# A change to a kernel

A Trainium2 kernel in raw Bass. Each change is traced through the code before it is run; then its result is given, and at the end why.

## The inputs

From the reference program:

~~~python
D_MODEL = 1024
BATCH = 1
SEQ = 256
DEPTH = 2
MEM_LEN = 256
HEAD_DIM = 64
ROPE_THETA = 10000.0
NORM_EPS = 1e-6
BLOCK = 128
SWA_HEADS = 8
SWA_KV_HEADS = 2
SWA_WINDOW = 128
MLA_HEADS = 8
MLA_Q_RANK = 384
MLA_KV_RANK = 256
MLA_NOPE_DIM = 64
MLA_ROPE_DIM = 32
MLA_V_DIM = 64
A_Q = SWA_HEADS * HEAD_DIM
A_KV = SWA_KV_HEADS * HEAD_DIM
EVEN_IN = A_Q + 2 * A_KV + MLA_Q_RANK + MLA_KV_RANK + MLA_ROPE_DIM
EVEN_SPLITS = [A_Q, A_Q + A_KV, A_Q + 2 * A_KV, A_Q + 2 * A_KV + MLA_Q_RANK,
               A_Q + 2 * A_KV + MLA_Q_RANK + MLA_KV_RANK]
EVEN_OUT = SWA_HEADS * HEAD_DIM + MLA_HEADS * MLA_V_DIM
DIL_HEADS = D_MODEL // HEAD_DIM
DIL_PATTERNS = ((128, 1), (512, 4), (2048, 16))
X_HEADS = 4
X_HEAD_DIM = 128
FFN_HIDDEN = -(-8 * D_MODEL // (3 * 256)) * 256
GRID_W = 64
CTX_LEN = 256
EPS = 1e-6
POOL_WINDOWS = (2, 4, 8, 16)
POOL_GROUPS = 4
POOL_GROUP_DIM = D_MODEL // 16
POOL_WIDTH = POOL_GROUPS * POOL_GROUP_DIM
SGU_CHUNK = 128
SGU_HEADS = 4
NA_KH = 8
def setup_inputs(seed=0):
    out = dict(first_inputs(seed))
    for name, value in second_inputs(seed + 1).items():
        if name != "x":
            out[name + "_2"] = value
    return out
def setup_inputs(seed=0):
    import zlib
    import numpy as np
    out = dict(_drawn_inputs(seed))
    spreads = {}
    factors = {'l0_mix_norm': 8.0,
     'l0_sinks': 7.463,
     'l0_q_norm': 8.0,
     'l0_kv_norm': 8.0,
     'l0_x_norm': 8.0,
     'l0_mem_norm': 8.0,
     'l0_ffn_norm': 6.231,
     'l1_mix_norm': 8.0,
     'l1_x_norm': 8.0,
     'l1_mem_norm': 8.0,
     'l1_ffn_norm': 6.571,
     'ctx_2': 21.48,
     'pool_scale_2': 2.708,
     'na_rpb_2': 7.528,
     'c_ctx_2': 8.0}
    for name, (base, spread) in spreads.items():
        noise = np.random.default_rng([zlib.crc32(name.encode()), seed]).standard_normal(out[name].shape)
        drawn = base * np.exp(spread * noise) if base else spread * noise
        out[name] = jnp.asarray(drawn.astype(out[name].dtype))
    for name, factor in factors.items():
        out[name] = (out[name] * factor).astype(out[name].dtype)
    return out
~~~

## The kernel

This version passes the check below. Parts that the changes do not touch are left out, as marked.

~~~python
from contextlib import ExitStack
import numpy as np
import concourse.bass as bass
from concourse import mybir
F32 = mybir.dt.float32
F32R = mybir.dt.float32r
I32 = mybir.dt.int32
ACT = mybir.ActivationFunctionType
ALU = mybir.AluOpType
AX = mybir.AxisListType
P = 128
D = 1024
KD = D // P
S = 256
NB = S // P
NEG = -1.0e30
# ... lines 17 to 20 left out
BANK = 512
SLOT = 2048
NRAW = 2
NSPLIT = 2
# ... lines 25 to 31 stand in the diff
VEC_A = [("l0_mix_norm", 8), ("l0_x_norm", 8), ("l0_mem_norm", 8), ("l0_ffn_norm", 8),
         ("l1_mix_norm", 8), ("l1_x_norm", 8), ("l1_mem_norm", 8), ("l1_ffn_norm", 8),
# ... lines 34 to 40 left out
        for name, rows in vecs:
# ... lines 42 to 45 left out
def constants():
    c = np.zeros((P, NCONST), np.float32)
    def put(name, a):
        lo, hi = CONST_COLS[name]
        c[:, lo:hi] = a
# ... lines 51 to 71 left out
    put("window", np.tile(np.where(inside, 0.0, NEG), (2, 4)))
# ... lines 73 to 79 left out
    put("sin_axial", np.sin(ang))
    inv32 = (np.float32(10000.0) ** (-np.arange(0, 64, 2, dtype=np.float32) / np.float32(64))).astype(np.float32)
    put("freq64", np.tile(inv32, 4)[:, None])
    inv16 = (np.float32(10000.0) ** (-np.arange(0, 32, 2, dtype=np.float32) / np.float32(32))).astype(np.float32)
# ... lines 84 to 89 stand in the diff
    d = q - np.arange(S)[None, :]
    causal = np.where(d >= 0, 0.0, NEG)
    swa = np.where((d >= 0) & (d <= 127), 0.0, NEG)
    n = np.zeros((S, S))
    for window, dil in ((128, 1), (512, 4), (2048, 16)):
# ... lines 95 to 107 left out
def build(nc, A, out):
    vcol = vec_columns()
    ctx = ExitStack()
    with ctx:
        def sb(name, shape, dt=F32):
            return ctx.enter_context(nc.sbuf_tensor(name, shape, dt))
        def sem(name):
            return ctx.enter_context(nc.semaphore(name))
# ... lines 116 to 118 left out
        RAW = sb("raw", [P, NRAW, SLOT])
        WH = sb("w_high", [P, NSPLIT, SLOT], F32R)
        WL = sb("w_low", [P, NSPLIT, SLOT], F32R)
        WK = sb("work", [P, 6400])
        BIAS = sb("bias", [P, NB, NA_H, S])
        MASK = sb("mask", [P, 3 * BANK])
        CST = sb("cst", [P, NCONST])
        ROPE = sb("rope", [P, 4, S])
        SM = sb("scores", [P, 3, BANK])
        PT = sb("probs_t", [P, 2, BANK])
        RSTD = sb("rstd", [P, 2 * S])
        TMP = sb("tmp", [P, 2, BANK])
        VEC = sb("vec", [P, 256])
        MODC = sb("mod", [P, 96, 2])
        MGAIN = sb("mgain", [P, 2, KD, 2])
        SILC = sb("silc", [P, KD, 32])
        SINK = sb("sink", [P, 2, SWA_H])
        STAT = sb("stat", [P, 3, 8])
        EPSC = sb("eps", [P, 1])
        SCRATCH = sb("scratch", [P, 16])
        BN = sb("bn", [P, 4, 10])
        PSACC = [ctx.enter_context(nc.psum_tensor(f"acc{i}", [P, BANK], F32)) for i in range(4)]
        PSS = [ctx.enter_context(nc.psum_tensor(f"pss{i}", [P, BANK], F32)) for i in range(2)]
        PST = ctx.enter_context(nc.psum_tensor("pst", [P, BANK], F32))
        PSO = ctx.enter_context(nc.psum_tensor("pso", [P, BANK], F32))
        SKEW = nc.dram_tensor("skew", [2, 120, 64, 127], F32, kind="Internal").ap()
        def const(name, rows=P):
            lo, hi = CONST_COLS[name]
            return CST[0:rows, lo:hi]
        ident, ones = const("ident"), const("ones")
# ... lines 149 to 161 left out
            def __init__(self, high, low):
                self.high, self.low = high, low
# ... lines 164 to 188 left out
        sq1 = wk(4352, KD, S)
        sq_x = view(BIAS, 0, (KD, S))
        sq2 = wk(0, KD, 2 * S)
# ... lines 192 to 203 left out
        ot = hr(0, 8, S)
# ... lines 205 to 209 left out
        order = []
        def kp(w):
            return w.rearrange("(k p) n -> p k n", p=P)
        def part(src, base, n, at=0):
# ... lines 214 to 216 left out
        def full(w, cols=256):
# ... lines 218 to 220 left out
        mod_units = [(l, c) for l in range(2) for c in range(0, 6 * D, 256)]
        mod_used, ahead = [], []
        def modulation(n):
            for l, c in mod_units[len(mod_used):len(mod_used) + n]:
                unit(part(kp(A["w_mod_2"][l])[:, :, c:c + 256], 0, 256), split=False)
                mod_used.append(1)
        SWA_LOTS, DIL_LOTS = 2, 1
        MODS = 8
        FFN_CHUNKS = [(0, 8), (8, 8), (16, 6)]
        ffn_turns = [("in", 0), ("in", 1), ("out", 0), ("in", 2), ("out", 1), ("out", 2)]
        def ffn2_turns(T):
            n = FFN2 // P * T // 2048
            turns = [("in", 0)]
            for c in range(n):
                turns += ([("in", c + 1)] if c + 1 < n else []) + [("out", c)]
            return turns
# ... lines 237 to 247 left out
        for l in range(2):
# ... lines 249 to 256 left out
            for kind, c in ffn_turns:
                first, tiles = FFN_CHUNKS[c]
# ... lines 259 to 266 left out
        for l in range(2):
# ... lines 268 to 279 left out
            for kind, c in ffn2_turns(T):
# ... lines 281 to 286 left out
                else:
                    cols = SLOT // tiles
                    for m in range(0, D, cols):
                        unit(part(kp(A["w_ff2_2"][l])[:, tiles * c:tiles * (c + 1), m:m + cols], 0, cols))
                        if l == 0 and m == 0:
# ... lines 292 to 298 stand in the diff
        for i, u in enumerate(order):
            if u[0]:
# ... lines 301 to 307 left out
        slot_of, landed, total = {}, {}, [0] * NRAW
# ... lines 309 to 319 left out
        swa_tasks = [two_blocks(halves(q_t(4, S), h, 0, S), swa_k[64 * (h % 2):64 * (h % 2) + 64, h // 4, :],
                                64 ** -0.5, swa, [va[:, b, 64 * (h // 4):64 * (h // 4) + 64] for b in range(NB)],
                                ot.tiles(h // 2, h // 2 + 1), 64, h, sink=h) for h in range(SWA_H)]
        mla_tasks = [two_blocks(mq[0:96, h, :], mk[0:96, h, :], 96 ** -0.5, causal,
                                [mv[:, b, 64 * h:64 * h + 64] for b in range(NB)],
                                ot.tiles(4 + h // 2, 5 + h // 2), 64, h) for h in range(MLA_H)]
        dil_tasks = [two_blocks(halves(q_t(8, S), h, 0, S), halves(k_t(8, S), h, 0, S), 64 ** -0.5, dil,
# ... lines 327 to 331 left out
        def na_tasks(l):
            T = 2 * S if l == 0 else S
            q, k = q_t(4, T), k_t(4, 2 * S)
            tasks = [dict(q=[halves(q, h, P * b, P * b + P)],
# ... lines 336 to 349 left out
        w_full = [sem(f"w_full{i}") for i in range(NRAW)]
        w_high = sem("w_high_done")
# ... lines 352 to 357 stand in the diff
        bias_done = sem("bias_done")
        phase = sem("phase")
# ... lines 360 to 367 left out
        s_free = sem("s_free")
# ... lines 369 to 376 left out
        o_free = sem("o_free")
# ... lines 378 to 385 left out
        out_sem = sem("out_sem")
        split_free = {}
# ... lines 388 to 393 stand in the diff
            return [list(range(i, min(i + per, m))) for i in range(0, m, per)]
# ... lines 395 to 409 left out
        sin_axial, cos_axial = table(const, "sin_axial"), table(const, "cos_axial")
# ... lines 411 to 419 left out
        FIRST = 4
# ... lines 421 to 427 stand in the diff
                fence(pe, st)
            def take(kt, n, base=0):
                s = st["split"]
                assert order[st["unit"]][0]
# ... lines 432 to 439 left out
            def bank():
                g = st["acc"]
                st["acc"] += 1
                if g >= 4:
                    pe.wait_ge(acc_free[g % 4], g // 4)
                return PSACC[g % 4]
# ... lines 446 to 456 left out
            def arriving(groups, ready):
                kt = len(groups[0][0][1])
                for k in range(kt):
                    need(ready(k))
                    for outs in groups:
# ... lines 462 to 466 left out
                        if k == kt - 1:
                            ins.then_inc(acc_full, 1)
            def groups_of(groups, ready):
                if ready is None:
                    for g in groups:
                        for dst, triples in g(bank()):
                            ins = product(dst, triples)
                        ins.then_inc(acc_full, 1)
# ... lines 475 to 494 left out
            def project(n, src, T=S, ready=None, m=2, kt=KD):
                for i in range(n):
                    turned(grid(take(kt, m * P), kt, m * P), [P * j for j in range(m)], src, kt, T,
                           ready=ready if i == 0 else None)
                    used()
            def values(n, src=None, blocks=(0, 1), ready=None):
                for i in range(n):
# ... lines 502 to 532 stand in the diff
                    st["sq"] += 1
                    pe.wait_ge(sq_done, st["sq"])
                    ins = mm(b[:, 0:T], ones, sq[:, k, 0:T], start=k == 0, stop=k == nt - 1)
                ins.then_inc(acc_full, 1)
            def copied(g):
                pe.wait_ge(acc_free[g % 4], g // 4 + 1)
            def rotate(raw, rot, name, g):
                copied(g)
                for r in raw:
                    rotated.setdefault(name, []).append(st["acc"])
                    st["rope"] += 1
                    b = bank()
                    p0, n = r.start_partition(), r.shape[0]
                    for j in range(r.shape[1]):
                        ins = mm(b[p0:p0 + n, S * j:S * j + S], rot[p0:p0 + n, p0:p0 + n], r[:, j, :],
# ... lines 548 to 555 stand in the diff
                def scores(i):
                    t = tasks[i - first]
                    if i >= 2:
                        pe.wait_ge(s_free, i - 1)
# ... lines 560 to 577 left out
                def output(i):
                    t = tasks[i - first]
                    pe.wait_ge(t_copied, i + 1)
                    if st["lot"] > 0 and (i == first or tasks[i - first - 1]["dst"] is not None):
                        pe.wait_ge(o_free, st["lot"])
# ... lines 583 to 588 left out
                    if t["dst"] is not None:
                        st["lot"] += 1
                        st["store"] += 1
                scores(first)
                scores(first + 1)
# ... lines 594 to 603 stand in the diff
                output(last - 1)
                st["task"] = last
            def by_tile(T):
                base, per = st["store"], BANK // T
                st["store"] += -(-KD // per)
                return lambda k: base + k // per + 1
            def turn_in(src):
                for j in range(4):
# ... lines 612 to 616 left out
                    ins.then_inc(acc_full, 1)
# ... lines 618 to 623 left out
            nc.tensor.transpose(b[:, 128:244], raw_vec[0:116, 1, :], ident[0:116, 0:116]).then_inc(acc_full, 1)
# ... lines 625 to 631 left out
            for l in range(2):
# ... lines 633 to 636 left out
                if l == 0:
# ... lines 638 to 646 left out
                    product(b[0:96, S:2 * S], [((wh[:, k, 64:160], wl[:, k, 64:160]),
                                                (AT[:, 0, k, 0:S], AT[:, 1, k, 0:S])) for k in range(KD)])\
                        .then_inc(acc_full, 1)
# ... lines 650 to 666 left out
                    for t in range(NB):
                        c = slice(P * t, P * t + P)
                        b = bank()
                        product(b[:].rearrange("p (h d) -> p h d", h=8),
                                [((ckvn.high[:, k, c], ckvn.low[:, k, c]), (heads(wh, k), heads(wl, k)))
                                 for k in range(2)]).then_inc(acc_full, 1)
                    used()
                    attention(swa_tasks + mla_tasks, SWA_LOTS)
                else:
                    for i in range(9):
# ... lines 677 to 680 left out
                        if i:
                            rotate(dil_raw[i - 1:i], const("rot64"), "dil", st["acc"] - 2 - (i > 1))
# ... lines 683 to 690 stand in the diff
                values(2, blocks=(2, 3))
                project(2, at_pair, ready=by_tile(S))
                attention(x_tasks)
                project(2, ot, m=4, kt=4, ready=by_head_tile(4))
# ... lines 695 to 710 left out
            for l in range(2):
# ... lines 712 to 721 left out
                ins.then_inc(acc_full, 1)
# ... lines 723 to 741 left out
                for s in range(T // S):
# ... lines 743 to 751 left out
                    ins.then_inc(acc_full, 1)
# ... lines 753 to 773 left out
                project(4, at_pair, T, ready=ready)
                mean_square(sq2 if T == 2 * S else sq1, KD, T)
# ... lines 776 to 787 stand in the diff
                            project(1, at_pair, T, ready=ready)
                            ready = None
                            step()
                        st["store"] += tiles * T // BANK
                        done[c] = st["store"]
                    else:
                        need(done[c])
                        cols = SLOT // tiles
                        for m in range(D // cols):
# ... lines 797 to 804 stand in the diff
                for j in range(2):
                    b = bank()
                    for k in range(4):
                        ins = nc.tensor.transpose(b[:, P * k:P * k + P], out_t[:, 4 * j + k, P * t:P * t + P], ident)
                    ins.then_inc(acc_full, 1)
            assert st["unit"] == len(order)
        @block.gpsimd
        def _(pool):
# ... lines 813 to 815 left out
            nc.gpsimd.memset(SILC[:], 0.0).then_inc(pad_zero, 1)
            def skew():
                pool.wait_ge(o_full, st["task"])
# ... lines 819 to 824 left out
                for i in range(16):
                    pool.wait_ge(w_low, ffn_split[0] + 2 * i)
                    l, j = i // 8, i % 8
                    src = bass.AP(tensor=WK[:].tensor, offset=127 * l, ap=[[6400, 120], [0, 8], [1, 127]])
                    pool.dma_start(SKEW[l][:, 8 * j:8 * j + 8, :], src).then_inc(skew_w, 16)
            def rope(raw, cosv, name):
                for g, r in zip(rotated[name], raw):
                    pool.wait_ge(acc_full, g + 1)
# ... lines 833 to 835 left out
            def attention(tasks):
                for t in tasks:
                    i = st["task"]
                    pool.wait_ge(inv_done, i + 1)
                    p = SM[:, i % 3, 0:S]
                    nc.gpsimd.tensor_scalar(p, p, STAT[:, i % 3, 6:7], None, ALU.mult).then_inc(p_done, 1)
                    st["task"] += 1
            def bias(l):
                if l == 0:
                    pool.wait_ge(skew_w, 16 * 18)
                for r in range(4):
                    for i in range(4):
                        src = bass.AP(tensor=SKEW.tensor, offset=(l * 120 + i + 7 - r) * 64 * 127 + 63,
                                      ap=[[126, 64], [15 * 64 * 127, NA_H], [1, 64]])
                        dst = BIAS[64 * (r % 2):64 * (r % 2) + 64, r // 2, :, 64 * i:64 * i + 64]
                        pool.dma_start(dst, src).then_inc(bias_in, 16)
# ... lines 852 to 855 left out
                nc.gpsimd.tensor_tensor(flat, flat, every, ALU.add).then_inc(bias_done, 1)
# ... lines 857 to 865 left out
            for l in range(2):
                if l:
                    pool.wait_ge(s_free, st["task"])
                nc.gpsimd.memset(wpool, 0.0).then_inc(pad_zero, 1)
                bias(l)
                rope(na_raw(2 * S if l == 0 else S), cos_axial, f"na{l}")
                attention(na_tasks(l))
            go()
# ... lines 874 to 880 stand in the diff
                     TMP[:, 0, 0:S].bitcast(I32)),
# ... lines 882 to 888 left out
                act.dma_start(dst, src).then_inc(done, 16)
            def bank():
                g = st["acc"]
                st["acc"] += 1
                act.wait_ge(acc_full, g + 1)
                return PSACC[g % 4], acc_free[g % 4]
            def split(n=1):
                for _ in range(n):
                    s = st["split"]
                    if s >= len(split_ids):
                        return
                    st["split"] += 1
                    u = split_ids[s]
                    act.wait_ge(w_full[slot_of[u]], landed[u])
                    if s >= NSPLIT:
                        act.wait_ge(*split_free[s - NSPLIT])
                    nw = order[u][1]
                    nc.scalar.activation(WH[:, s % NSPLIT, 0:nw], RAW[:, slot_of[u], 0:nw], ACT.Copy)\
                        .then_inc(w_high, 1)
            def copy_out(dst, src=lambda b: b[:, 0:BANK]):
                b, free = bank()
                nc.scalar.activation(dst, src(b), ACT.Copy).then_inc(free, 1)
# ... lines 911 to 913 left out
            def squares(src, sq, nt, T, res=False):
                nc.scalar.activation(SCRATCH[:, st["roots"]:st["roots"] + 1], EPSC[:], ACT.Sqrt)
                st["roots"] += 1
                for k in range(nt):
                    if res:
# ... lines 919 to 933 stand in the diff
                        for k in range(KD * i // n, KD * (i + 1) // n):
                            nc.scalar.activation(sq[:, k, 0:T], XC[:, k, 0:T], ACT.Square).then_inc(sq_done, 1)
                st["acc"] += n
            def root(nt, T, at=0):
                b, free = bank()
                nc.scalar.activation(RSTD[:, at:at + T], b[:, 0:T], ACT.Sqrt, scale=1.0 / (nt * P),
                                     bias=EPSC[:]).then_inc(free, 1)
            def tmp_like(i, d):
                return view(TMP, BANK * (i % 2), tuple(d.shape[1:]))
            def highs(dsts, ready=None):
                for d in dsts:
# ... lines 945 to 951 left out
                    nc.scalar.activation(d.high, tmp_like(i, d.high), ACT.Copy).then_inc(high_done, 1)
            def shifted_highs(l, which, T):
                k = 0
                for d in chunks(at_pair.tokens(0, T), KD, T):
# ... lines 956 to 960 left out
                    for j in range(d.high.shape[1]):
                        for s in range(T // S):
                            c, m = slice(S * s, S * s + S), 48 * l + 24 * which + k
                            ins = nc.scalar.activation(d.high[:, j, c], t[:, j, c], ACT.Identity,
                                                       bias=MODC[:, m, s:s + 1])
                        k += 1
                    ins.then_inc(high_done, 1)
# ... lines 968 to 975 stand in the diff
                        act.wait_ge(o_full, j - 1)
                    nc.scalar.activation(PT[:, j % 2, :], PST[:], ACT.Copy).then_inc(t_copied, 1)
                def output(j):
                    d = tasks[j - first]["dst"]
                    if d is not None:
                        st["lot"] += 1
                        highs([d], ready=(o_free, st["lot"]))
                for t in tasks:
                    i = st["task"]
                    act.wait_ge(max_done, i + 1)
                    n = BANK // t["nq"]
                    for j in range(t["nq"]):
                        s = SM[:, i % 3, n * j:n * j + n]
                        ins = nc.scalar.activation(s, s, ACT.Exp, bias=STAT[:, i % 3, j:j + 1],
                                                   accum_out=STAT[:, i % 3, 4 + j:5 + j])
                    if t["sink"] is not None:
                        ins = nc.scalar.activation(STAT[:, i % 3, 2:4], STAT[:, i % 3, 0:2], ACT.Exp,
                                                   bias=SINK[:, 0, t["sink"]:t["sink"] + 1])
# ... lines 994 to 1010 stand in the diff
                    copy_out(dst[:, 2 * j:2 * j + 2, :], shape2)
            act.wait_ge(pad_zero, 2)
            b, free = bank()
            nc.scalar.activation(VEC[:, 0:117], b[:, 0:117], ACT.Copy)
            nc.scalar.activation(VEC[:, 128:244], b[:, 128:244], ACT.Copy).then_inc(free, 1)
# ... lines 1016 to 1025 left out
            for l in range(2):
# ... lines 1027 to 1031 left out
                if l == 0:
# ... lines 1033 to 1039 left out
                    b, free = bank()
                    nc.scalar.activation(va, b[:, 0:S].rearrange("p (a n) -> p a n", a=2), ACT.Copy)
                    nc.scalar.activation(kr[:, 0, :], b[64:96, S:2 * S], ACT.Copy).then_inc(free, 1)
# ... lines 1043 to 1068 left out
                        copy_out(mk[0:64, 2 * i:2 * i + 2, :], lambda b: shape2(b)[0:64])
                    st["acc"] += 5
# ... lines 1071 to 1077 stand in the diff
                        copy_out(dst, shape2)
                        split()
                        st["acc"] += i > 0
                    for i in range(4):
# ... lines 1082 to 1093 stand in the diff
                st["res"] = first + st["res"]
                squares(XC, sq1, KD, S, res=True)
# ... lines 1096 to 1114 left out
                for kind, c in ffn_turns:
                    tiles = FFN_CHUNKS[c][1]
                    if kind == "in":
                        for m in range(0, tiles, 2):
                            b, free = bank()
# ... lines 1120 to 1122 left out
                            nc.scalar.activation(SM[:, i % 2, :], b[:], ACT.Silu).then_inc(free, 1)
# ... lines 1124 to 1136 left out
            for l in range(2):
# ... lines 1138 to 1190 left out
                for b3 in range(3):
                    for m in range(KD):
                        b, free = bank()
# ... lines 1194 to 1197 left out
                        nc.scalar.activation(SM[:, i % 2, 0:T], b[:, 0:T], ACT.Sigmoid).then_inc(free, 1)
# ... lines 1199 to 1202 left out
                residual_squares(4, sq2 if T == 2 * S else sq1, T)
                root(KD, T)
# ... lines 1205 to 1213 stand in the diff
                                if m or c or n[0]:
                                    act.wait_ge(stored, st["store"])
                                nc.scalar.activation(SM[:, i % 2, :], b[:], ACT.Relu).then_inc(relu_done, 1)
                                st["sig"] += 1
# ... lines 1218 to 1232 stand in the diff
                for j in range(2):
                    copy_out(out_nat[:, b, BANK * j:BANK * j + BANK])
# ... lines 1235 to 1240 left out
        def _(dve):
# ... lines 1242 to 1250 left out
            def bank():
                g = st["acc"]
                st["acc"] += 1
                dve.wait_ge(acc_full, g + 1)
                return PSACC[g % 4], acc_free[g % 4]
            def own(free):
                dve.wait_ge(free, (st["acc"] - 1) // 4 + 1)
            def split(n=1):
                for _ in range(n):
                    s = st["split"]
                    if s >= len(split_ids):
                        return
                    st["split"] += 1
                    u = split_ids[s]
                    dve.wait_ge(w_high, s + 1)
                    nw = order[u][1]
                    V.tensor_tensor(WL[:, s % NSPLIT, 0:nw], RAW[:, slot_of[u], 0:nw],
                                    WH[:, s % NSPLIT, 0:nw].bitcast(F32), ALU.subtract).then_inc(w_low, 1)
                    raw_free[u] = (w_low, s + 1)
# ... lines 1270 to 1339 left out
            def memory(l, lo=0, hi=4):
                gain = vcol[f"l{l}_mem_norm"]
                for n, d in list(enumerate(mem_chunks()))[lo:hi]:
                    i = room()
                    t = tmp_like(i, d.high)
                    for j in range(2):
                        k = 2 * n + j
                        ins = V.tensor_scalar(t[:, j, :], memn[:, k, :], VEC[:, gain + k:gain + k + 1], None, ALU.mult)
# ... lines 1348 to 1364 stand in the diff
                    ins.then_inc(rope_done, 1)
                    dve.wait_ge(rope_done, st["turned"])
                dve.wait_ge(stored, st["store"])
                for i, r in enumerate(raw):
                    b, free = bank()
# ... lines 1370 to 1373 left out
                    V.tensor_tensor(tmp, rot, sinv(r), ALU.mult).then_inc(free, 1)
# ... lines 1375 to 1383 left out
            def residual_bank(m, gate, T):
                b, free = bank()
                if gate is None:
                    dst = XC[:, m[0]:m[-1] + 1, 0:S]
                    V.tensor_tensor(dst, dst, b[:, 0:BANK].rearrange("p (a n) -> p a n", a=2), ALU.add)\
                        .then_inc(free, 1)
                else:
                    for j, k in enumerate(m):
                        for s in range(T // S):
                            c = slice(S * s, S * s + S)
                            ins = V.scalar_tensor_tensor(XC[:, k, c], b[:, T * j + S * s:T * j + S * s + S],
# ... lines 1395 to 1402 stand in the diff
                    sm = STAT[:, i % 3, 4:4 + t["nq"]]
                    if t["sink"] is not None:
                        link(V.tensor_tensor(sm, sm, STAT[:, i % 3, 2:4], ALU.add))
# ... lines 1406 to 1409 left out
                def output(i):
                    t = tasks[i - first]
                    if t["dst"] is not None:
                        dve.wait_ge(o_full, i + 1)
                        n = room()
                        V.tensor_copy(tmp_like(n, t["dst"].high), PSO[:, 0:S].rearrange("p (a n) -> p a n", a=1))\
                            .then_inc(o_free, 1)
                        pending.append((n, t["dst"], None))
                for t in tasks:
# ... lines 1419 to 1430 left out
                    ins.then_inc(s_free, 1)
                    dve.wait_ge(s_free, i + 1)
# ... lines 1433 to 1437 left out
                        ins = V.tensor_scalar(nmax, nmax, SINK[:, 1, h:h + 1], None, ALU.min)
# ... lines 1439 to 1449 stand in the diff
            dve.wait_ge(first_in, 16 * FIRST)
            posf, turns = SM[:, 1, 0:S], SM[:, 1, S:2 * S]
# ... lines 1452 to 1471 left out
            for l in range(2):
# ... lines 1473 to 1476 left out
                if l == 0:
# ... lines 1478 to 1489 left out
                    rope(swa_raw, sin64)
                    st["acc"] += 8
                    split(2)
# ... lines 1493 to 1499 stand in the diff
                        split()
                        if i:
# ... lines 1502 to 1513 stand in the diff
                split(4)
                st["acc"] += 3 + 2
                attention(x_tasks)
# ... lines 1517 to 1523 left out
                for kind, c in ffn_turns:
                    tiles = FFN_CHUNKS[c][1]
                    if kind == "in":
                        for m in range(0, tiles, 2):
# ... lines 1528 to 1531 left out
                            b, free = bank()
                            i = room()
                            d = hidden(c, S).tiles(m, m + 2)
                            V.tensor_tensor(TMP[:, i % 2, :], SM[:, st["sig"] % 2, :], b[:], ALU.mult).then_inc(free, 1)
# ... lines 1536 to 1547 left out
            for l in range(2):
# ... lines 1549 to 1580 left out
                for s in range(T // S):
                    b, free = bank()
# ... lines 1583 to 1598 left out
                for b3 in range(3):
                    for m in range(KD):
# ... lines 1601 to 1603 left out
                        b, free = bank()
# ... lines 1605 to 1608 left out
                        V.tensor_tensor(tmp if b3 else y, SM[:, i % 2, 0:T], b[:, 0:T], ALU.mult).then_inc(free, 1)
# ... lines 1610 to 1625 left out
                        split()
# ... lines 1627 to 1635 stand in the diff
                                dve.wait_ge(relu_done, st["relu"])
                                i = room()
                                V.tensor_tensor(TMP[:, i % 2, :], SM[:, st["sig"] % 2, :], b[:], ALU.mult)\
                                    .then_inc(free, 1)
# ... lines 1640 to 1643 left out
                    else:
                        nu = D * tiles // SLOT
                        nbk = 8 * T // BANK
                        for i in range(nu):
                            for m in banks(8, T)[i * nbk // nu:(i + 1) * nbk // nu]:
# ... lines 1649 to 1656 stand in the diff
        @block.sync
        def _(sp):
            for at, i in enumerate(landing):
                if at >= NRAW:
                    sp.wait_ge(*raw_free[landing[at - NRAW]])
                for base, n, col, src in order[i][2]:
                    kt = src.shape[1]
                    slot = RAW[:, at % NRAW, base:base + kt * n].rearrange("p (k n) -> p k n", k=kt)
                    sp.dma_start(slot[:, :, col:col + src.shape[2]], src).then_inc(w_full[at % NRAW], 16)
# ... lines 1666 to 1685 left out
~~~

## The check

Each version is built for the chip and then run in the instruction-level simulator with its race detector on. The run must end, and the outputs must be finite and agree with the reference within bounds. A version can fail by a data race, a semaphore race, a deadlock, NaN or inf, wrong values, a read of memory that it has not written, or a refusal by the build. The simulator fills memory that was never written with NaN and refuses most reads of bytes that still belong to an earlier tile.

## Change 1, to the kernel above

~~~diff
--- before.py
+++ after.py
@@ -25,7 +25,8 @@
 CONST_COLS = {}
 _at = 0
 for _name, _width in (("ident", 128), ("ones", 128), ("rot64", 128), ("rot_mla", 128), ("rot_axial", 128),
-                      ("window", 256), ("cos_axial", 256), ("sin_axial", 256), ("freq64", 1), ("freq_mla", 1)):
+                      ("window", 256), ("cos_axial", 256), ("sin_axial", 256), ("freq64", 1), ("freq_mla", 1),
+                      ("sel", 2)):
     CONST_COLS[_name] = (_at, _at + _width)
     _at += _width
 NCONST = _at
@@ -84,6 +85,10 @@
     f = np.zeros((P, 1))
     f[64:96, 0] = np.tile(inv16, 2)
     put("freq_mla", f)
+    sel = np.zeros((P, 2))
+    for g in range(4):
+        sel[32 * g, 0] = sel[32 * g + 1, 1] = 1.0
+    put("sel", sel)
     return c
 def masks():
     q = np.arange(S)[:, None]
@@ -292,7 +297,6 @@
                             modulation(1)
                             ahead.append(len(order) - 1)
         assert len(mod_used) == len(mod_units)
-        FFN2_LOTS = (1, 4, 7)
         split_ids = [i for i, u in enumerate(order) if u[0]]
         landing = split_ids[0:NSPLIT]
         nth = 0
@@ -352,6 +356,8 @@
         w_low = sem("w_low_done")
         w_free = sem("w_free")
         rows_copied = sem("rows_copied")
+        cols_full = sem("cols_full")
+        cols_free = sem("cols_free")
         acc_full = sem("acc_full")
         acc_free = [sem(f"acc_free{i}") for i in range(4)]
         rope_done = sem("rope_done")
@@ -388,6 +394,7 @@
         rotated = {}
         ffn_split = []
         raw_free = {}
+        pair_bank, cols_bank = {}, {}
         block = ctx.enter_context(nc.Block())
         def banks(m, T):
             per = BANK // T
@@ -421,7 +428,7 @@
         @block.tensor
         def _(pe):
             st = {"phase": 0, "acc": 0, "unit": 0, "split": 0, "task": 0, "sq": 0, "lot": 0, "freed": 0, "store": 0,
-                  "lots": 0, "rope": 0}
+                  "pair": 0, "rope": 0}
             mm = nc.tensor.matmul
             waited = [0]
             def go():
@@ -502,31 +509,37 @@
                     straight(grid(take(KD, 256), KD, 256), 256, src or at_pair, KD, list(blocks),
                              ready if i == 0 else None)
                     used()
-            class Modulation:
-                def __init__(self, b):
-                    self.i, self.b = 0, b
-                def step(self):
-                    u = st["unit"]
-                    assert not order[u][0] and self.i < MODS
-                    st["unit"] += 1
-                    pe.wait_ge(w_full[slot_of[u]], landed[u])
-                    w = RAW[:, slot_of[u], :].rearrange("p (k n) -> p k n", k=KD)
-                    r, c = 32 * (self.i // 2), 256 * (self.i % 2)
-                    for k in range(KD):
-                        ins = mm(self.b[r:r + 32, c:c + 256], SILC[:, k, :], w[:, k, :],
-                                 start=k == 0, stop=k == KD - 1)
-                    self.i += 1
-                    ins.then_inc(w_free, 1)
-                    st["freed"] += 1
-                    raw_free[u] = (w_free, st["freed"])
-            def modulation_columns(lots=1):
-                st["lots"] += lots
-                pe.wait_ge(rows_copied, st["lots"])
-                for rows in (RSTD[:], SM[:, 2, :])[0:lots]:
-                    b = bank()
-                    for c in range(4):
-                        ins = nc.tensor.transpose(b[:, P * c:P * c + P], rows[:, P * c:P * c + P], ident)
-                    ins.then_inc(acc_full, 1)
+            def modulate(accs, cols):
+                u, q = st["unit"], st["freed"]
+                assert not order[u][0]
+                st["unit"] += 1
+                if q % 2 and st["pair"] < q // 2:
+                    columns()
+                if q % 2 == 0:
+                    pair_bank[q // 2], cols_bank[q // 2] = accs[q // 2 % 2], cols
+                pe.wait_ge(w_full[slot_of[u]], landed[u])
+                w = RAW[:, slot_of[u], :].rearrange("p (k n) -> p k n", k=KD)
+                c = 256 * (q % 2)
+                for k in range(KD):
+                    r = 32 * (k % 4)
+                    ins = mm(pair_bank[q // 2][r:r + 32, c:c + 256], SILC[:, k, :], w[:, k, :],
+                             start=k < 4, stop=k >= 4)
+                ins.then_inc(w_free, 1)
+                st["freed"] += 1
+                raw_free[u] = (w_free, st["freed"])
+            def columns():
+                p = st["pair"]
+                st["pair"] += 1
+                pe.wait_ge(rows_copied, p + 1)
+                if p:
+                    pe.wait_ge(cols_free, p)
+                for c in range(4):
+                    ins = mm(cols_bank[p][:, 2 * c:2 * c + 2], RSTD[:, P * c:P * c + P], const("sel"),
+                             start=True, stop=True)
+                ins.then_inc(cols_full, 1)
+            def all_columns():
+                while st["pair"] < st["freed"] // 2:
+                    columns()
             def mean_square(sq, nt, T):
                 b = bank()
                 for k in range(nt):
@@ -548,8 +561,10 @@
                                  start=True, stop=True)
                     ins.then_inc(acc_full, 1)
             def attention(tasks, lots=0):
-                mods = [Modulation(PSACC[(st["acc"] + 2 + i) % 4]) for i in range(lots)]
-                copied(st["acc"] - 1)
+                accs = [PSACC[(st["acc"] + 1 + i) % 4] for i in range(2)]
+                cols = PSACC[(st["acc"] + 3) % 4]
+                for g in range(st["acc"] - 4 if lots else st["acc"] - 1, st["acc"]):
+                    copied(g)
                 pe.wait_ge(rope_done, st["rope"])
                 first = st["task"]
                 last = first + len(tasks)
@@ -594,10 +609,8 @@
                 for i in range(first, last):
                     if i + 2 < last:
                         scores(i + 2)
-                    if mods and (i - first) % (len(tasks) // (lots * MODS)) == 0:
-                        if mods[0].i == MODS:
-                            mods.pop(0)
-                        mods[0].step()
+                    if lots and (i - first) % (len(tasks) // (lots * MODS)) == 0:
+                        modulate(accs, cols)
                     turn(i)
                     if i > first:
                         output(i - 1)
@@ -683,8 +696,10 @@
                     values(3)
                     attention(dil_tasks, DIL_LOTS)
                 project(1, ot, ready=by_head_tile(8))
-                modulation_columns(DIL_LOTS if l else SWA_LOTS)
-                project(3, ot)
+                all_columns()
+                project(2, ot)
+                pe.wait_ge(cols_free, st["pair"])
+                project(1, ot)
                 project(1, at_pair.tokens(S, 2 * S))
                 mean_square(sq1, KD, S)
                 project(1, at_pair.tokens(S, 2 * S))
@@ -776,12 +791,11 @@
                 ready = by_tile(T)
                 tiles = 2048 // T
                 done = {}
-                mods = [Modulation(b) for b in (PSO, PSS[0], PSS[1])]
+                pe.wait_ge(s_free, st["task"])
+                pe.wait_ge(o_free, st["lot"])
                 def step():
                     if l == 0:
-                        if mods[0].i == MODS:
-                            mods.pop(0)
-                        mods[0].step()
+                        modulate((PSO, PSS[0]), PSS[1])
                 for kind, c in ffn2_turns(T):
                     if kind == "in":
                         for m in range(tiles // 2):
@@ -797,8 +811,9 @@
                             project(1, hidden(c, T), T, m=cols // P, kt=tiles)
                             if m == 0:
                                 step()
-                        if l == 0 and c in FFN2_LOTS:
-                            modulation_columns()
+                if l == 0:
+                    all_columns()
+                    pe.wait_ge(cols_free, st["pair"])
             mean_square(sq1, KD, S)
             go()
             for t in range(NB):
@@ -874,7 +889,7 @@
         @block.scalar
         def _(act):
             st = {"phase": 0, "chain": 0, "acc": 0, "task": 0, "sig": 0, "split": 0, "store": 0, "res": [], "lot": 0,
-                  "mods": 0, "roots": 0}
+                  "pair": 0, "roots": 0}
             go = lambda: fence(act, st)
             for done, src, dst in (
                     (first_in, bass.AP(tensor=A["positions"].tensor, offset=0, ap=[[0, P], [1, S]]),
@@ -919,15 +934,13 @@
                         g = st["res"][k * len(st["res"]) // nt]
                         act.wait_ge(acc_free[g % 4], g // 4 + 1)
                     nc.scalar.activation(sq[:, k, 0:T], src[:, k, 0:T], ACT.Square).then_inc(sq_done, 1)
-            def residual_squares(units, sq, T, rows=None):
+            def residual_squares(units, sq, T):
                 nc.scalar.activation(SCRATCH[:, st["roots"]:st["roots"] + 1], EPSC[:], ACT.Sqrt)
                 st["roots"] += 1
                 n = KD * T // BANK
                 for u in range(units):
                     if u < units - 1:
                         split()
-                    elif rows is not None:
-                        modulation_rows(rows)
                     for i in range(n * u // units, n * (u + 1) // units):
                         g = st["acc"] + i
                         act.wait_ge(acc_free[g % 4], g // 4 + 1)
@@ -968,8 +981,9 @@
             def shape(n):
                 return lambda b: b[:, 0:BANK].rearrange("p (a n) -> p a n", a=n)
             shape2 = shape(2)
-            def attention(tasks):
+            def attention(tasks, lots=0):
                 first = st["task"]
+                pairs = st["pair"]
                 def probs(j):
                     act.wait_ge(t_full, j + 1)
                     if j >= 2:
@@ -994,17 +1008,20 @@
                     ins.then_inc(exp_done, 1)
                     if i > first:
                         probs(i - 1)
+                    if lots:
+                        modulation_rows(pairs + (i - first) * lots * MODS // len(tasks) // 2)
                     if i > first + 2:
                         output(i - 3)
                     st["task"] += 1
                 probs(st["task"] - 1)
                 for j in range(max(first, st["task"] - 3), st["task"]):
                     output(j)
-            def modulation_rows(*src):
-                for b, rows in zip(src, (RSTD[:], SM[:, 2, :])):
-                    st["mods"] += MODS
-                    act.wait_ge(w_free, st["mods"])
-                    nc.scalar.activation(rows, b[:], ACT.Copy).then_inc(rows_copied, 1)
+            def modulation_rows(upto):
+                while st["pair"] < upto:
+                    p = st["pair"]
+                    st["pair"] += 1
+                    act.wait_ge(w_free, 2 * p + 2)
+                    nc.scalar.activation(RSTD[:], pair_bank[p][:], ACT.Copy).then_inc(rows_copied, 1)
             def turned_in(dst):
                 st["res"] = list(range(st["acc"], st["acc"] + 4))
                 for j in range(4):
@@ -1071,7 +1088,7 @@
                     for i in range(NB):
                         copy_out(mv[:, i, :])
                     split()
-                    attention(swa_tasks + mla_tasks)
+                    attention(swa_tasks + mla_tasks, SWA_LOTS)
                 else:
                     act.wait_ge(skew_w, 16 * 18)
                     for i, dst in enumerate(dil_raw):
@@ -1082,12 +1099,10 @@
                         copy_out(v_dil[:, :, S * i:S * i + S], shape2)
                         split()
                         st["acc"] += i == 0
-                    attention(dil_tasks)
-                lots = DIL_LOTS if l else SWA_LOTS
-                modulation_rows(*[PSACC[(st["acc"] + 2 + i) % 4] for i in range(lots)])
+                    attention(dil_tasks, DIL_LOTS)
+                modulation_rows(l * SWA_LOTS * MODS // 2 + (DIL_LOTS if l else SWA_LOTS) * MODS // 2)
                 residual(1)
                 split()
-                st["acc"] += lots
                 first = st["res"]
                 residual(3)
                 split(3)
@@ -1205,9 +1220,13 @@
                 split()
                 shifted_highs(l, 1, T)
                 tiles = 2048 // T
+                steps = 2 * st["pair"]
                 for kind, c in ffn2_turns(T):
                     if kind == "in":
                         for m in range(0, tiles, 2):
+                            if l == 0:
+                                modulation_rows((steps - 1) // 2)
+                                steps += 1
                             for n in banks(2, T):
                                 b, free = bank()
                                 g, i = st["acc"] - 1, st["sig"]
@@ -1218,15 +1237,17 @@
                                 highs([hidden(c, T).tiles(m + n[0], m + n[-1] + 1)],
                                       ready=(acc_free[g % 4], g // 4 + 1))
                             split()
-                    elif (kind, c) == ffn2_turns(T)[-1]:
-                        residual_squares(D * tiles // SLOT, sq2 if l == 0 else sq1, T, rows=PSS[1] if l == 0 else None)
-                        st["acc"] += l == 0
                     else:
-                        st["acc"] += 8 * T // BANK
-                        split(D * tiles // SLOT)
-                        if l == 0 and c in FFN2_LOTS:
-                            modulation_rows((PSO, PSS[0])[FFN2_LOTS.index(c)])
-                            st["acc"] += 1
+                        if l == 0:
+                            modulation_rows((steps - 1) // 2)
+                            steps += 1
+                        if (kind, c) == ffn2_turns(T)[-1]:
+                            residual_squares(D * tiles // SLOT, sq2 if l == 0 else sq1, T)
+                        else:
+                            st["acc"] += 8 * T // BANK
+                            split(D * tiles // SLOT)
+                if l == 0:
+                    modulation_rows(len(mod_units) // 2)
             root(KD, S)
             go()
             for b in range(NB):
@@ -1348,17 +1369,18 @@
                     ins.then_inc(val_done, 1)
                     pending.append((i, d, None))
                 flush()
-            def modulation():
-                n = MODS
-                b, free = bank()
-                m = 2 * st["mod"]
-                bm = vcol["b_mod_2"] + m
-                four = lambda a: a.rearrange("p (j c) -> p j c", c=4)
-                for s in range(2):
-                    cols = b[:].rearrange("p (c j r) -> p j c r", c=4, r=32)[:, 0:n // 2, :, s]
-                    ins = V.tensor_tensor(four(MODC[:, m:m + 2 * n, s]), cols, four(VEC[:, bm:bm + 2 * n]), ALU.add)
-                ins.then_inc(free, 1)
-                st["mod"] += n
+            def modulation(upto):
+                while st["mod"] < upto:
+                    p = st["mod"]
+                    st["mod"] += 1
+                    dve.wait_ge(cols_full, p + 1)
+                    bm = vcol["b_mod_2"] + 4 * p
+                    bias = VEC[:, bm:bm + 4]
+                    V.tensor_tensor(MODC[:, 4 * p:4 * p + 4, :],
+                                    cols_bank[p][:, 0:8].rearrange("p (c s) -> p c s", s=2),
+                                    bass.AP(tensor=bias.tensor, offset=bias.offset,
+                                            ap=[list(bias.ap[0]), list(bias.ap[1]), [0, 2]]), ALU.add)\
+                        .then_inc(cols_free, 1)
             def rope(raw, sinv, wide=None):
                 def turned(ins):
                     st["turned"] += 1
@@ -1395,8 +1417,9 @@
                                                          MODC[:, gate + k, s:s + 1], XC[:, k, c], ALU.mult, ALU.add)
                     ins.then_inc(free, 1)
                 own(free)
-            def attention(tasks):
+            def attention(tasks, lots=0):
                 first = st["task"]
+                pairs = st["mod"]
                 def inverse(i):
                     t = tasks[i - first]
                     dve.wait_ge(exp_done, i + 1)
@@ -1439,11 +1462,15 @@
                     ins.then_inc(max_done, 1)
                     if i > first:
                         inverse(i - 1)
+                    if lots:
+                        modulation(pairs + ((i - first - 1) * lots * MODS // len(tasks) - 1) // 2)
                     if i > first + 2:
                         output(i - 3)
                     st["task"] += 1
                 n = st["task"]
                 inverse(n - 1)
+                if lots:
+                    modulation(pairs + (lots * MODS - 2) // 2)
                 for i in range(n - 3, n):
                     output(i)
                 flush()
@@ -1493,7 +1520,7 @@
                     rope(mla_raw, sin_mla, wide=mk[64:96, :, :])
                     st["acc"] += 2
                     split()
-                    attention(swa_tasks + mla_tasks)
+                    attention(swa_tasks + mla_tasks, SWA_LOTS)
                 else:
                     for i in range(9):
                         st["acc"] += 1
@@ -1502,12 +1529,12 @@
                             rope(dil_raw[i - 1:i], sin64)
                     split(3)
                     st["acc"] += 3
-                    attention(dil_tasks)
+                    attention(dil_tasks, DIL_LOTS)
                 for m in banks(8, S):
                     residual_bank(m, None, S)
                     split()
-                    for _ in range((DIL_LOTS if l else SWA_LOTS) if m[0] == 0 else 0):
-                        modulation()
+                    if m[0] == 0:
+                        modulation(l * SWA_LOTS * MODS // 2 + (DIL_LOTS if l else SWA_LOTS) * MODS // 2)
                 st["acc"] += 1
                 split()
                 norm(XC, chunks(at_pair.tokens(0, S), KD, S), S, vcol[f"l{l}_x_norm"], halfway=split)
@@ -1627,9 +1654,16 @@
                 mod_norm(l, 1, T)
                 split()
                 tiles = 2048 // T
+                steps = 2 * st["mod"]
                 for kind, c in ffn2_turns(T):
+                    if l == 0 and kind == "out":
+                        modulation((steps - 2) // 2)
+                        steps += 1
                     if kind == "in":
                         for m in range(0, tiles, 2):
+                            if l == 0:
+                                modulation((steps - 2) // 2)
+                                steps += 1
                             for n in banks(2, T):
                                 b, free = bank()
                                 st["relu"] += 1
@@ -1649,8 +1683,8 @@
                                 residual_bank(m, 48 * l + 40, T)
                             if i < nu - 1 or (kind, c) != ffn2_turns(T)[-1]:
                                 split()
-                        if l == 0 and c in FFN2_LOTS:
-                            modulation()
+                if l == 0:
+                    modulation(len(mod_units) // 2)
             plain_norm(XC, out_t, vcol["final_g_2"])
             go()
             assert st["split"] == len(split_ids)
~~~

### Trace

1. The hunks in order.
- Constants: `sel` [128,2] is added to `CONST_COLS` and filled.
- `FFN2_LOTS` goes. Semaphores `cols_full`, `cols_free` and dicts `pair_bank`, `cols_bank` arrive.
- PE: `Modulation` and `modulation_columns` become `modulate`, `columns`, `all_columns`. Attention takes three PSACC banks; FFN2 takes PSO, PSS[0], PSS[1].
- ACT: `modulation_rows(upto)` copies each pair's bank to RSTD, during attention and FFN2. The `acc` bumps for lots go.
- DVE: `modulation(upto)` adds bias from `cols_bank` into MODC, without `bank()`.

2. Arithmetic of a pair. For k=0..7, `r = 32 * (k % 4)` and `start=k < 4`. Quadrant 0 takes k=0 (start) and k=4 (accumulate); quadrant 3 takes 3 and 7. Does quadrant 1's start harm quadrant 0? The Trainium skill's PSUM page limits the clearing to the bank times the quadrants written, so no. The odd unit's start at c=256 clears bits, not data, and columns 0..255 are already complete. All 128 rows and 512 columns are written before ACT copies `pair_bank[p][:]`.

3. Reduction. `RSTD[:, P*c:P*c+P]` as lhsT against `sel` gives out[j,s] = sum over g of RSTD[32g+s, 128c+j], since `sel[32g,0]` and `sel[32g+1,1]` are 1. That is the full K sum for stream s. Other SILC columns are zero from `memset(SILC[:], 0.0)`. Columns 2c..2c+1 hold chunk c, and `"p (c s) -> p c s"` maps them to MODC[4p+c,s]. Pair p covers 512 model columns, four chunks; pair 12 starts at 48, layer 1. The bias AP repeats each of four VEC columns twice with step 0. The DVE add has one PSUM input and one SBUF input, which is legal.

4. Counts. There are 48 units, 24 pairs. SWA+MLA: 16 tasks, 16 units, pairs 0..7. Dilated: 16 heads, 8 units, pairs 8..11. FFN2 must take 24: T=512, tiles=4, each chunk gives 2 "in" steps and 1 "out" step; the old `FFN2_LOTS` ending at 7 fits 8 chunks, so 24. Every phase starts on an even q.

5. Can RSTD be overwritten while `columns(p)` reads it? ACT writes pair p+1 after w_free >= 2p+4. That increment comes from unit q=2p+3, which first runs `columns()` for p, because `q % 2 and st["pair"] < q // 2`. The Trainium skill says matmuls complete in program order, so the read is finished. Pair p+2 reuses p's bank only after `rows_copied` p+1 was met there. The later `root` waits for an `acc_full` issued after `all_columns()`. Closed.

6. RSTD's earlier readers: the DVE norm before attention precedes its `max_done`, which ACT waits for before the copy. In FFN2, ACT first copies after units 24 and 25, beyond the highs that depend on the norm. The omitted norm lines are not visible, but the pass-through of at_pair to PE imposes that order.

7. Are the attention banks free? With acc=a, accs are a+1, a+2 and cols a+3. `copied(g)` covers a-4..a-1, hence all four banks. Afterwards `project(1, ot)` uses a; `all_columns()` waits every `rows_copied`; `project(2)` uses a+1, a+2; `cols_free` is met before a+3. The ordinary `bank()` wait would not cover these reads, but the added waits do. Bank counters: PE, ACT and DVE all drop their extra `acc` increments together, and 1+2+1 banks match DVE's `banks(8, S)` of four.

8. Deadlock in SWA? At offset d, PE issues q=d. d=1: q=1, w_free 2. ACT at d=2 has upto 1 and copies pair 0. PE at d=3 runs `columns(0)`; it needs only ACT d=2. DVE at d=4 has upto (4-2)//2=1 and waits cols_full 1, from PE d=3. PE reaches d=3 after output of task 1. Middle: `columns(3)` at d=9 needs cols_free 3, from DVE d=8. Last: PE d=15 runs `columns(6)`; after its loop DVE waits upto 7. PE gets there after output 13, needing o_free of 11 (in output 12), given by DVE d=14. Pair 7 closes in `all_columns()` after ACT's `modulation_rows(8)`.

9. Dilated, relative pairs: `columns(0)` at PE d=6, ACT copy at d=4 (unit 1 issued at d=2), DVE at d=7: ((6*8//16)-1)//2=1. At d=6 it gives 0. The same one-task distance holds, and the final upto is 3 with `columns(2)` at d=14.

10. FFN2. Call the items j=0..23. PE step s at odd q needs the ACT copy made at the start of item s: s=3, q=27, `columns(12)`; ACT at j=3 has upto 26//2=13 and waits w_free 26, steps 0 and 1. DVE at j=4 has upto 26//2=13, needing step 3. `columns(13)` at s=5 needs cols_free 13, given by DVE at j=4. No cycle. Does ACT's weight split ahead of item s need a unit freed only by step s? NSPLIT=2 bounds the lookahead; the landing lines are left out, so only the printed two-split lookahead can be used, and it needs units of earlier steps.

11. End of FFN2: s=23, q=47, runs `columns(22)`; ACT copied pair 22 before `residual_squares`. Its `acc_free` waits need the remaining project, which PE issues before `all_columns()`. Then ACT copies pair 23 and DVE reaches 24; `cols_free` guards PSS[1]. On entry `s_free` and `o_free` guard the score and output banks after attention. Layer 1 reuses PSO and PSS after rows_copied and cols_free.

12. MODC's writes reach their reads in the norm: PE waits the final `cols_free` before `mean_square`, and the norm follows that through ACT's root. The dicts are filled while PE is traced, ahead of ACT and DVE. CST grows by 8 bytes; the constant load is omitted but follows NCONST by name.

13. Nothing found fails. The riskiest access is ACT's repeated overwrite of the single RSTD buffer, closed by `columns()` preceding the odd unit's `w_free` increment. The residual risk lies in omitted landing and norm lines. The forecast is a pass.

Verdict before the run: it passes the check (chance of passing: 86 in 100).

### Result

The version passed the check. It also gave the right result on a Trainium2 chip.

## Why change 1 passed

A near version deadlocked:

~~~text
DeadlockException: Deadlock detected!
simulate(): machine quiescent with 17 timeline(s) still parked — deadlock:
  core 0 I-14707: parked on SemWait { wait: SyncWait { sync_type: semaphore, id: 135, ant_name: Some("inv_done"), wait_mode: sem_ge_imm, wait_value: Some(25), wait_reg: None }, receive_overhead_ns: 35 }
  core 0 I-15601: parked on SemWait { wait: SyncWait { sync_type: semaphore, id: 138, ant_name: Some("t_full"), wait_mode: sem_ge_imm, wait_value: Some(23), wait_reg: None }, receive_overhead_ns: 4 }
[cut]
~~~

From that version to this one:

~~~diff
--- before.py
+++ after.py
@@ -514,5 +514,5 @@
                 assert not order[u][0]
                 st["unit"] += 1
-                if q % 2 and q > 2:
+                if q % 2 and st["pair"] < q // 2:
                     columns()
                 if q % 2 == 0:
~~~

The place most likely to break is the first odd unit after a phase boundary. `all_columns()` has already reduced every finished pair, so at q=17 both `st["pair"]` and `q // 2` are 8. `if q % 2 and st["pair"] < q // 2:` therefore skips `columns()`. At q=25 both are 12, with the same result.

The near version tests `q > 2`. At q=17 it runs `columns()` for pair 8, which waits `rows_copied` 9. ACT gives that only after `w_free` 18, and unit 17 itself makes that increment, behind the wait. The cycle is certain on every schedule, and the rule comes from the code.

The message fits. With 16 tasks in the first attention and, likely, four cross-attention tasks, the dilated ones start at 20. Eight units over 16 tasks put unit 17 before `turn(22)`. `t_full` thus stops at 22, and ACT's `probs(22)` is likely the wait for 23. Exponentials and inverses through task 23 are done, and Pool likely waits `inv_done` 25 for task 24. The printed part does not show PE's `rows_copied` wait.

Within a phase, the next odd unit reduces the previous pair before its own `w_free` increment. Across a phase, `all_columns()` does so. Both protect the single RSTD buffer.

The trace in hindsight. The forecast was right. Steps 8 and 9 decided it: their `columns()` and upto counts recompute, and step 9's first dilated `columns()` at d=6 agrees with the guard. The trace never tested d=2, unit 17, where the near version stops.

Step 5 is false at boundaries: "unit q=2p+3, which first runs `columns()` for p". For p=7 (q=17) and p=11 (q=25) the guard skips it; the earlier `all_columns()` made the read. Step 13 repeats this as "closed by `columns()` preceding the odd unit's `w_free` increment".

Steps 6, 10 and 12 rested on omitted norm, landing and constant-load lines, and step 3 on the unprinted fill of SILC. The pass settles those doubts for the simulator, and the correct chip result supports them there.

To carry over. When a deferred step is drained at a phase end and also run inside a later unit, check the first units after the drain: the deferred step must not wait for an increment that its own unit makes afterwards.
